# A change to a kernel

A Trainium2 kernel in raw Bass. Each change is traced through the code before it is run; then its result is given, and at the end why.

## The inputs

From the reference program:

~~~python
D_MODEL = 1024
BATCH = 1
SEQ = 128
DEPTH = 2
DEC_BATCH = 1
DEC_SEQ = 512
PAST_LEN = 128
GRID_W = 64
EPS = 1e-6
ML_HEADS = 4
ML_DIM = 64
ML_WIDTH = ML_HEADS * ML_DIM
ML_CHUNK = 128
CM_GROUPS = 4
CM_DIM = 64
CM_WIDTH = CM_GROUPS * CM_DIM
CM_CHUNK = 128
MLA_HEADS = 8
MLA_NOPE = 64
MLA_ROPE = 32
MLA_V = 64
MLA_Q_RANK = 256
MLA_KV_RANK = 256
MLA_WIDTH = MLA_HEADS * MLA_V
MLA_QBLOCK = 128
ROPE_AXIS = MLA_ROPE // 2
ROPE_THETA = 10000.0
MIX_WIDTH = ML_WIDTH + CM_WIDTH + MLA_WIDTH
IN_SPLITS = (ML_WIDTH, ML_WIDTH, ML_WIDTH, ML_WIDTH, ML_HEADS, ML_HEADS, ML_HEADS, ML_HEADS, CM_WIDTH, CM_WIDTH, MLA_Q_RANK, MLA_KV_RANK, MLA_ROPE)
IN_COLS = 4 * ML_WIDTH + 4 * ML_HEADS + 2 * CM_WIDTH + MLA_Q_RANK + MLA_KV_RANK + MLA_ROPE
PEER_HEADS = 8
PEER_NKEYS = 128
PEER_EXPERTS = PEER_NKEYS * PEER_NKEYS
PEER_DKEY = 256
PEER_TOPK = 16
PEER_TOKBLOCK = 128
kernel_name = 'hybrid_mlstm_sgu_mla_peer_diffusion_step'
~~~

The reference program's inputs, by name, type and shape:

~~~text
x_prompt: float32 [1, 128, 1024]
x_sample: float32 [1, 512, 1024]
c: float32 [1, 1024]
cache_mla_ckv: float32 [1, 2, 128, 256]
cache_mla_krope: float32 [1, 2, 128, 32]
state_mlstm_C: float32 [1, 2, 2, 4, 64, 64]
state_mlstm_n: float32 [1, 2, 2, 4, 64]
state_mlstm_m: float32 [1, 2, 2, 4]
c_ctx: float32 [1024]
norm1_g: float32 [2, 1024]
ada_w: float32 [2, 1024, 6144]
ada_b: float32 [2, 6144]
w_in: float32 [2, 1024, 2096]
mlstm_gate_b: float32 [2, 16]
cm_norm_g: float32 [2, 256]
cm_ws: float32 [2, 4, 128, 128]
cm_b: float32 [2, 4, 128]
mla_q_norm_g: float32 [2, 256]
mla_w_uq: float32 [2, 256, 768]
mla_kv_norm_g: float32 [2, 256]
mla_w_ukv: float32 [2, 256, 1024]
w_out: float32 [2, 1024, 1024]
norm2_g: float32 [2, 1024]
peer_w_q: float32 [2, 1024, 2048]
peer_subkeys: float32 [2, 2, 128, 128]
peer_u: float32 [2, 16384, 1024]
peer_v: float32 [2, 16384, 1024]
final_g: float32 [1024]
~~~

## The kernel

This version passes the check below. Parts that the changes do not touch are left out, as marked.

~~~python
import math
from contextlib import ExitStack
import numpy as np
import concourse.bass as bass
from concourse import mybir
F32 = mybir.dt.float32
F32R = mybir.dt.float32r
BF16 = mybir.dt.bfloat16
U32 = mybir.dt.uint32
ALU = mybir.AluOpType
ACT = mybir.ActivationFunctionType
AX = mybir.AxisListType
P = 128
D = 1024
# ... lines 15 to 30 left out
NKEYS = 128
# ... lines 32 to 35 left out
GB = 64
# ... lines 37 to 40 left out
TD = T - TG
NB = TD // GB
# ... lines 43 to 46 left out
BODIES = NKEYS // BODY
EXPERTS = NKEYS * NKEYS
# ... lines 49 to 59 left out
    def sem(self, name):
        if self.cleared:
            return self.cleared.pop()
        s = self.nc.alloc_semaphore(name)
        self.sems.append(s)
        return s
# ... lines 66 to 72 left out
def build_program(nc, a, o):
    K = Counts(nc)
# ... lines 75 to 90 left out
    gates_dram = nc.dram_tensor("gates_dram", [NB, P, NKEYS * GB], F32, kind="Internal").ap()
    def normalise(act, dve, pe, which, n, first=lambda: None, between=lambda t: None):
        sh, sc = 2 * which, 2 * which + 1
        xn, places = n["x_n"], n["places"]
        if act is not None:
            def high(t):
                act.wait_ge(n["ta"], t + 1)
                act.wait_ge(n["td"], t + 1)
                act.activation(n["hi"](t), n["whole"](t), ACT.Copy).then_inc(n["hs"], 1)
# ... lines 100 to 112 left out
        if dve is not None:
# ... lines 114 to 121 left out
            def low(t):
                dve.wait_ge(n["hs"], t + 1)
                dve.tensor_tensor(n["lo"](t), n["whole"](t), n["hi"](t), ALU.subtract).then_inc(n["ls"], 1)
# ... lines 125 to 152 left out
    def squares(act, sem, done, t, junk):
        act.activation(junk, x[:, t, :], ACT.Square, accum_out=ss[:, t:t + 1]).then_inc(sem, 1)
        act.wait_ge(sem, done + 1)
# ... lines 156 to 224 left out
    skT, y_gated = place(24576, ("skT", [P, 2, NKEYS], F32), ("y_gated", [P, 2, 256], F32))
# ... lines 226 to 236 left out
    topi, rest1, rest, cand = place(
        115040, ("topi", [P, NT, RH, 2, TOP], U32), ("rest1", [P, NT, NKEYS], F32), ("rest", [P, NT, NCAND], F32),
# ... lines 239 to 243 left out
    gmat, = place(88608, ("gmat", [P, 2, NKEYS, GB], F32))
    stage, hot1, hot2 = place(154656, ("stage", [P, 3, 2 * GB], F32), ("hot1", [P, HOTS, 4, NKEYS], F32),
                              ("hot2", [P, HOTS, 4, NKEYS], F32))
    iota, = place(178720, ("iota", [P, NKEYS], F32))
    v_first, = place(24576, ("v_first", [P, D], F32))
    y, v_rest = place(88608, ("y", [P, GT, D], F32), ("v_rest", [P, 3, D], F32))
    gt, v_hi, v_lo, a_hi, a_lo, dots, dots_now, u_hi = place(
        121376, ("gt", [P, 2, NB, 4, GB], F32), ("v_hi", [P, 2, D], F32R), ("v_lo", [P, 2, D], F32R),
# ... lines 252 to 268 left out
    FIRST = (0, 1, 2, 4, 8, 12, 2 * KD)
    first_mod = dict(slot=[K.sem(f"first_slot{i}") for i in range(len(FIRST) - 1)], used=K.sem("first_used"))
    with nc.Block() as block:
        @block.sync
        def _(sp):
            sp.dma_start(c_rows[:, :, :], a["c"].partition_broadcast(P)).then_inc(c_load0, 16)
            for i in range(len(FIRST) - 1):
                lo, hi = FIRST[i], FIRST[i + 1]
                sp.dma_start(first_ring[:, lo:hi, :], a["ada"][DEPTH - 1, 4 * KD + lo:4 * KD + hi].rearrange("j p d -> p j d")
# ... lines 278 to 312 left out
    K.cleared = list(K.sems)
# ... lines 314 to 327 left out
    n1 = dict(tp=K.sem("n1_psum"), ta=K.sem("n1_act"), td=K.sem("n1_dve"), rt=K.sem("n1_root"),
              xn=K.sem("n1_xn"), x_n=xn, hs=K.sem("n1_hi_ready"), ls=K.sem("n1_lo_ready"), hi=lambda t: n1_hi[:, :, t * P:(t + 1) * P], lo=lambda t: n1_lo[:, :, t * P:(t + 1) * P],
# ... lines 330 to 333 left out
    def project(l):
        def done(c):
            return NT * (c + 1) if c < CMQ else NT * CMQ + 4 * (c - CMQ + 1)
        with nc.Block() as block:
# ... lines 338 to 396 left out
            def _(act):
                def high_w(c):
                    if c >= 1:
                        act.wait_ge(w_slot[c % 2], 16 * ((c + 1) // 2))
                    if c >= 2:
                        act.wait_ge(proj_psum, done(c - 2))
# ... lines 403 to 543 left out
    def mix_and_retrieve(l):
# ... lines 545 to 560 left out
        with nc.Block() as block:
# ... lines 562 to 608 left out
            def _(pe):
# ... lines 610 to 658 left out
                def lead(n):
                    s, d, t = place_of(n)
                    span = slice(t * P, (t + 1) * P)
# ... lines 662 to 668 left out
                def middle(n):
                    s, d, t = place_of(n)
                    span = slice(t * P, (t + 1) * P)
                    pe.wait_ge(w_exp, n + 1)
                    for m in range(H):
                        hp, hh = m // 2, m % 2
                        part = slice(hp * HD, (hp + 1) * HD)
# ... lines 676 to 681 left out
                def back(n):
                    s, d, t = place_of(n)
                    span = slice(t * P, (t + 1) * P)
# ... lines 685 to 702 left out
                    for m in range(H):
                        hp, hh = m // 2, m % 2
                        h = hh * 2 + hp
                        part = slice(hp * HD, (hp + 1) * HD)
# ... lines 707 to 729 left out
                def scores(n):
                    h, t = units[n]
                    lo, hi, _ = keys(t)
# ... lines 733 to 738 left out
                    mid = min(hi, lo + 512)
                    ins = pe.matmul(ps[:, b, 0:mid - lo], q, kT[0:QK, h, lo:mid], start=True, stop=True)
                    if hi > mid:
                        ins = pe.matmul(ps[:, b + 1, 0:hi - mid], q, kT[0:QK, h, mid:hi], start=True, stop=True)
# ... lines 743 to 913 left out
            def _(act):
# ... lines 915 to 956 left out
                def exponentials(n):
                    h, t = units[n]
                    lo, hi, _ = keys(t)
# ... lines 960 to 963 left out
                    act.activation(prob[:, n % 2, 0:hi - lo],
                                   ps[:, b:b + 2, :].rearrange("p a b -> p (a b)")[:, 0:hi - lo], ACT.Exp,
                                   bias=amax[:, n % 4, 1:2], scale=SCALE, accum_out=amax[:, n % 4, 2:3]).then_inc(p_ready, 1)
                weights(0)
                for g in range(AH // 2):
                    b = 2 * (g % 2)
                    act.wait_ge(k_psum, g + 1)
                    for i in range(2):
                        part = slice(i * HD, (i + 1) * HD)
# ... lines 973 to 1120 left out
            def _(dve):
# ... lines 1122 to 1148 left out
                fwd, bwd_rows = slice(0, H), slice(32, 32 + H)
                for lo, hi in ((0, P), (P, T)):
                    dve.tensor_tensor_scan(r_b[fwd, lo:hi], one_col[fwd, :].to_broadcast([H, hi - lo]), r_f[fwd, lo:hi], 0.0, ALU.mult, ALU.add)
                    rv = slice(hi - 1, lo - 1 if lo else None, -1)
                    link(dve.tensor_tensor_scan(r_b[bwd_rows, rv], one_col[bwd_rows, :].to_broadcast([H, hi - lo]), r_f[bwd_rows, rv], 0.0,
                                                ALU.mult, ALU.add))
                link(dve.tensor_tensor(rowq[:, R_A, :], r_i[:, :], r_b[:, :], ALU.subtract))
                for lo, hi in ((0, P), (P, T)):
                    rv = slice(hi - 1, lo - 1 if lo else None, -1)
                    dve.tensor_tensor_scan(r_u[fwd, lo:hi], rowq[fwd, R_A, lo:hi], rowq[fwd, R_A, lo:hi],
                                           m0[fwd, 0:1] if lo else 0.0, ALU.max, ALU.max)
                    link(dve.tensor_tensor_scan(r_u[bwd_rows, rv], rowq[bwd_rows, R_A, rv], rowq[bwd_rows, R_A, rv],
                                                m0[bwd_rows, 0:1] if lo else 0.0, ALU.max, ALU.max))
# ... lines 1162 to 1178 left out
                for g in range(H):
                    span = slice(g * HD, (g + 1) * HD)
# ... lines 1181 to 1212 left out
                def taken(n):
# ... lines 1214 to 1219 left out
                    if s < NT - 1:
                        to = 5 if s == 0 else s + 1
                        for m in range(H):
                            hp, hh = m // 2, m % 2
                            h = hh * 2 + hp
                            part = slice(hp * HD, (hp + 1) * HD)
# ... lines 1226 to 1245 left out
                def maxima(n):
                    h, t = units[n]
                    lo, hi, _ = keys(t)
# ... lines 1249 to 1252 left out
                    link(dve.tensor_reduce(amax[:, n % 4, 0:1],
                                           ps[:, b:b + 2, :].rearrange("p a b -> p (a b)")[:, 0:hi - lo], AX.X, ALU.max))
# ... lines 1255 to 1308 left out
                def mixed_in(n):
                    c, t = out_order[n]
                    span = slice(c * 256, (c + 1) * 256)
# ... lines 1312 to 1399 left out
                                     pos12[:, :, :, :].rearrange("p n t (h s) -> p (n t) s h", **by_rank)))
                eighth, fourth, whole, start = (posw[:, n, :, :] for n in range(4))
                i_at, j_at = posf[:, 0, :, :], posf[:, 1, :, :]
                link(dve.tensor_scalar(eighth, eighth, -1.0, 0.0, ALU.add, ALU.max))
                link(dve.scalar_tensor_tensor(fourth, fourth, -6.0, eighth, ALU.add, ALU.max))
                link(dve.scalar_tensor_tensor(i_at, whole, -48.0, fourth, ALU.add, ALU.max))
                dve.tensor_scalar(eighth, i_at, 8.0, 8.0, ALU.mult, ALU.add)
                link(dve.tensor_scalar(fourth, i_at, 4.0, 24.0, ALU.mult, ALU.add))
                link(dve.scalar_tensor_tensor(eighth, i_at, 16.0, eighth, ALU.mult, ALU.min))
                link(dve.scalar_tensor_tensor(fourth, i_at, 48.0, fourth, ALU.add, ALU.min))
                link(dve.tensor_tensor(start, eighth, fourth, ALU.min))
                link(dve.tensor_tensor(j_at, whole, start, ALU.subtract))
                dve.wait_ge(gate_exp, RH)
                link(dve.tensor_reduce(gsum[:, 0, :, :].rearrange("p t h -> p (t h)"),
                                       best[:, :, :, :].rearrange("p t h s -> p (t h) s"), AX.X, ALU.add))
                dve.reciprocal(gsum[:, 1, :, :], gsum[:, 0, :, :]).then_inc(gate_sums, 1)
                flat = posf[:, :, :, :].rearrange("p a t s -> p (a t) s")
                for r in range(TOP):
                    dve.tensor_scalar(hot[:, r, :, :], flat, float(r), None, ALU.is_equal).then_inc(hot_ready, 1)
                dve.wait_ge(topf_ready, 2 * RH)
                for r in range(TOP):
                    spots = hot[:, r, :, :].rearrange("p n (s h) -> p n s h", h=RH)
                    dve.wait_ge(hot_ready, r + 1)
                    dve.tensor_tensor(spots, spots, topf[:, :, :, r, :].rearrange("p a t h -> p (a t) h").unsqueeze(2).to_broadcast([P, 2 * NT, TOP, RH]),
                                      ALU.mult).then_inc(hot_times, 1)
                dve.wait_ge(d_load, 48)
                dve.wait_ge(picked, 1)
                dve.tensor_scalar(chosen[:, :, :], ps[:, 3, 0:TG].rearrange("p (t s) -> p t s", t=GT), base[:, 0:1], None, ALU.add)
    def h_part(hl, g):
        return ((hg_hi, hg_lo) if g == 0 else (hd_hi, hd_lo))[hl]
    def h_tile(hl, t):
        if t < GT:
            return h_part(hl, 0)[:, :, t * P:(t + 1) * P]
        return h_part(hl, 1)[:, :, (t - GT) * P:(t - GT + 1) * P]
    def whole2(t):
        return norm2[:, t % 2, :].rearrange("p (k s) -> p k s", k=KD)
    out_order = [(c, t) for c in range(2) for t in range(NT)] + [
        (2, 0), (2, 1), (2, 2), (3, 0), (3, 1), (2, 3), (3, 2), (2, 4), (3, 3), (3, 4)]
    queries = [(0, 0), (1, 0), (0, 1), (1, 1)] + [(j, half) for j in range(2, 2 * RH) for half in range(2)]
    def query_at(j, half):
        return queries.index((j, half))
    d_load = K.sem("d_load")
    n2_psum = K.sem("n2_psum")
    n2_act = K.sem("n2_act")
    n2_dve = K.sem("n2_dve")
    n2_root = K.sem("n2_root")
    n2_xn = K.sem("n2_xn")
    hi_ready = K.sem("hi_ready")
    lo_ready = K.sem("lo_ready")
    pq_psum = K.sem("pq_psum")
    wq_high = K.sem("wq_high")
    wq_split = K.sem("wq_split")
    pq_taken = K.sem("pq_taken")
    sc_psum = K.sem("sc_psum")
    sc_taken = K.sem("sc_taken")
    d_chain = K.sem("d_chain")
    gate_in = K.sem("gate_in")
    gate_exp = K.sem("gate_exp")
    gate_done = K.sem("gate_done")
    top_step = K.sem("top_step")
    cand_ready = K.sem("cand_ready")
    pairs_done = K.sem("pairs_done")
    pool_chain = K.sem("pool_chain")
    topf_ready = K.sem("topf_ready")
    gate_sums = K.sem("gate_sums")
    shares_psum = K.sem("shares_psum")
    hot_ready = K.sem("hot_ready")
    hot_times = K.sem("hot_times")
    picked = K.sem("picked")
    rows_psum = K.sem("rows_psum")
    rows_back = K.sem("rows_back")
    e_load = K.sem("e_load")
    u_in = [K.sem(f"u_in{i}") for i in range(4)]
    row_in = [K.sem(f"row_in{i}") for i in range(RING)]
    staged = K.sem("staged")
    hots_ready = K.sem("hots_ready")
    hots_pool = K.sem("hots_pool")
    hots_act = K.sem("hots_act")
    far = K.sem("far")
    pool_quads = K.sem("pool_quads")
    hots_used = K.sem("hots_used")
    gm_taken = K.sem("gm_taken")
    gm_stored = [K.sem(f"gm_stored{i}") for i in range(2)]
    g_own = K.sem("g_own")
    g_part = K.sem("g_part")
    def gather(pool, n):
        table, m = ("u_rows", n) if n < GT * SLOTS else ("v_rows", n - GT * SLOTS)
# ... lines 1487 to 1492 stand in the diff
        with nc.Block() as block:
            @block.sync
            def _(sp):
                for j in range(4):
                    sp.dma_start(u_raw[:, j, :, :], a["u"][l, j]).then_inc(u_in[j], 16)
                def store(i, b):
# ... lines 1499 to 1515 stand in the diff
                    store(i, 0)
                    store(i, 1)
                store(turns - 1, 0)
                store(turns - 1, 1)
            @block.vector
            def _(dve):
                dve.wait_ge(e_load, 16)
                dve.sem_inc(staged, 1)
                with dve.Fori(0, turns) as i:
                    dve.tensor_copy(stage[:, :, :], slots[:, :, bass.ds(i * (2 * GB), 2 * GB)]).then_inc(staged, 1)
                    dve.wait_ge(staged, i + 2)
                    for q in range(2 * quads):
                        s = q % HOTS
                        dve.wait_ge(hots_used, i * (2 * quads) + q + 1)
                        for r in range(4):
                            n = q * 4 + r
                            if r == 0:
                                dve.tensor_scalar(hot2[:, s, r, :], iota[:, :], stage[:, 1, n:n + 1], None, ALU.is_equal)
                            ins = dve.tensor_scalar(hot1[:, s, r, :], iota[:, :], stage[:, 0, n:n + 1], stage[:, 2, n:n + 1],
                                                    ALU.is_equal, ALU.mult)
                        ins.then_inc(hots_ready, 1)
                    dve.wait_ge(hots_ready, i * (2 * quads) + 2 * quads)
                    dve.wait_ge(hots_pool, i * (2 * quads) + 2 * quads)
                    dve.wait_ge(hots_act, i * (2 * quads) + 2 * quads)
            @block.gpsimd
            def _(pool):
                for s in mixer_sems:
                    pool.sem_clear(s)
                pool.wait_ge(e_load, 16)
                with pool.Fori(0, turns) as i:
                    pool.wait_ge(staged, i + 2)
                    for q in range(2 * quads):
                        pool.wait_ge(hots_used, i * (2 * quads) + q + 1)
                        pool.sem_inc(pool_quads, 1)
                        for r in range(1, 3):
                            n = q * 4 + r
                            ins = pool.tensor_scalar(hot2[:, q % HOTS, r, :], iota[:, :], stage[:, 1, n:n + 1], None, ALU.is_equal)
                        ins.then_inc(hots_pool, 1)
                for n in range(PER):
                    gather(pool, n)
            @block.tensor
            def _(pe):
                pe.sem_inc(hots_used, HOTS)
                with pe.Fori(0, turns) as i:
                    for q in range(2 * quads):
                        s = q % HOTS
                        pe.wait_ge(hots_ready, i * (2 * quads) + q + 1)
                        pe.wait_ge(hots_pool, i * (2 * quads) + q + 1)
                        pe.wait_ge(hots_act, i * (2 * quads) + q + 1)
                        pe.wait_ge(gm_taken, i * (2 * quads) + q + 1)
                        for r in range(4):
                            ins = pe.matmul(ps[:, q % 8, r * P:(r + 1) * P], hot2[:, s, r, :], hot1[:, s, r, :], start=True, stop=True)
                        ins.then_inc(hots_used, 1)
                pe.wait_ge(gm_taken, turns * 2 * quads + 1)
                for _ in range(4):
                    pe.matmul(ps[:, 0, :], hot2[:, 0, 0, :], hot1[:, 0, :, :].rearrange("p a b -> p (a b)"), start=True, stop=True)
            @block.scalar
            def _(act):
                act.sem_inc(gm_taken, 8)
                act.sem_inc(gm_stored[0], 16)
                act.sem_inc(gm_stored[1], 16)
                act.wait_ge(e_load, 16)
                with act.Fori(0, turns) as i:
                    def gather(n):
                        b, q = n // quads, n % quads
                        if q == 0:
                            act.wait_ge(gm_stored[b], i * 16 + 16)
                        act.wait_ge(hots_used, i * (2 * quads) + n + 1 + HOTS)
                        act.activation(gmat[:, 1 - b, :, q * 4:(q + 1) * 4], ps[:, n % 8, :].rearrange("p (t k) -> p k t", t=4),
                                       ACT.Copy).then_inc(gm_taken, 1)
                    act.wait_ge(staged, i + 2)
                    for q in range(2 * quads):
                        row = hot2[:, q % HOTS, 3, :]
                        act.wait_ge(hots_used, i * (2 * quads) + q + 1)
                        act.activation(row, iota[:, :], ACT.Square, bias=stage[:, 1, q * 4 + 3:q * 4 + 4], scale=-1.0).then_inc(far, 1)
                        if q >= 2:
                            gather(q - 2)
                        act.wait_ge(far, i * (2 * quads) + q + 1)
                        act.activation(row, row, ACT.Relu, bias=one_col[:, 0:1], scale=-1.0).then_inc(hots_act, 1)
                    gather(2 * quads - 2)
                    gather(2 * quads - 1)
    K.cleared = list(mixer_sems)
    v_in = [K.sem(f"v_in{i}") for i in range(4)]
    g_in = [K.sem(f"g_in{i}") for i in range(2)]
    u_high = K.sem("u_high")
    u_split = K.sem("u_split")
    v_high = K.sem("v_high")
    v_split = K.sem("v_split")
    hid_psum = K.sem("hid_psum")
    hid_act = K.sem("hid_act")
    gated = K.sem("gated")
    a_high = K.sem("a_high")
    a_ready = K.sem("a_ready")
    out_psum = K.sem("out_psum")
    row_used = K.sem("row_used")
    dots_done = K.sem("dots_done")
    dots_act = K.sem("dots_act")
    weights_now = K.sem("weights_now")
    f_chain = K.sem("f_chain")
    x_done = K.sem("x_done")
    f_squares = K.sem("f_squares")
    out_tile = K.sem("out_tile")
    w_first = K.sem("w_first")
    late_sems = u_in + row_in + gm_stored + [g_load] + [
        s for s in mixer_sems if s not in K.cleared] + K.sems[K.sems.index(gm_stored[1]) + 1:]
    early_sems = [s for s in K.sems if s not in late_sems and s not in mixer_sems]
    rested_sems = [s for s in late_sems if s not in row_in and s is not g_load]
    DOT_BODIES = BODIES // 2
    DOTS = GT * SLOTS
    def v_raw(b):
        return v_first[:, :] if b % 4 == 0 else v_rest[:, b % 4 - 1, :]
    def experts(l):
        with nc.Block() as block:
            @block.sync
            def _(sp):
                def load_u(g, b):
                    sp.wait_ge(u_split, g * BODY + b - 3)
                    sp.dma_start(u_raw[:, b % 4, :, :], a["u"][l, g * BODY + b]).then_inc(u_in[b % 4], 16)
                def load_v(g, b):
                    if b >= 4 or not isinstance(g, int):
                        sp.wait_ge(v_split, g * BODY + b - 3)
                    sp.dma_start(v_raw(b), a["v"][l, g * BODY + b]).then_inc(v_in[b % 4], 16)
                def load_g(g, q):
                    sp.wait_ge(gated, g * BODY + 4 * q - 4)
                    sp.dma_start(gt[:, q % 2, :, :, :].rearrange("p b k t -> p b (k t)"),
                                 gates_dram[:, :, bass.ds((g * BODY + 4 * q) * GB, 4 * GB)].rearrange("b p n -> p b n")
                                 ).then_inc(g_in[q % 2], 16)
                def body(g, last=False):
                    for b in range(BODY):
                        if not last or b < 4:
                            load_u(g, b + 4)
# ... lines 1647 to 1655 stand in the diff
                body(BODIES - 1, last=True)
                sp.wait_ge(hid_psum, NKEYS + 2)
                sp.dma_start(w_raw[0], a["w_first"][l]).then_inc(w_first, 16)
                sp.wait_ge(w_first, 16)
            @block.tensor
            def _(pe):
                pe.sem_inc(hid_psum, 2)
                pe.sem_inc(out_psum, 4)
                def hidden(g, b):
                    pe.wait_ge(u_split, g * BODY + b + 1)
                    if not isinstance(g, int) or g * BODY + b >= 2:
                        pe.wait_ge(a_ready, g * BODY + b - 1)
                    for k in range(KD):
                        for n, (wl, hl) in enumerate(PASSES):
                            ins = pe.matmul(ps[:, b % 2, 0:TD], (u_hi, u_lo)[wl][:, b % 2, k, :], (hd_hi, hd_lo)[hl][:, k, :],
                                            start=(k == 0 and n == 0), stop=(k == KD - 1 and n == 2))
                    ins.then_inc(hid_psum, 1)
                def outputs(g, b, first=False, last=False):
                    pe.wait_ge(v_split, g * BODY + b + 1)
                    pe.wait_ge(a_ready, g * BODY + b + 1)
                    for t in range(NT - GT):
                        for n, (al, vl) in enumerate(PASSES):
                            for half in range(2):
                                ins = pe.matmul(ps[:, 2 + 2 * t + half, :], (a_hi, a_lo)[al][:, b % 4, t * P:(t + 1) * P],
                                                (v_hi, v_lo)[vl][:, b % 2, half * 512:(half + 1) * 512],
                                                start=(first and n == 0), stop=(last and n == 2))
                        if last:
                            ins.then_inc(out_tile, 1)
                    if not last:
                        ins.then_inc(out_psum, 1)
                def body(g, first=False, last=False):
                    for b in range(BODY):
                        if not last or b < BODY - 2:
                            hidden(g, b + 2)
                        outputs(g, b, first=first and b == 0, last=last and b == BODY - 1)
                for k in range(KD):
                    pe.matmul(ps[:, 7, 0:TD], hd_hi[:, 0, 0:P], hd_hi[:, k, :], start=True, stop=True)
                hidden(0, 0)
                hidden(0, 1)
                body(0, first=True)
                with pe.Fori(1, BODIES - 1) as i:
                    body(i)
                body(BODIES - 1, last=True)
            @block.scalar
            def _(act):
                def high_u(g, b):
                    act.wait_ge(u_in[b % 4], g * 32 + b // 4 * 16 + 16)
                    act.wait_ge(hid_psum, g * BODY + b + 1)
                    act.activation(u_hi[:, b % 2, :, :], u_raw[:, b % 4, :, :], ACT.Copy).then_inc(u_high, 1)
                def high_v(g, b):
                    act.wait_ge(v_in[b % 4], g * 32 + b // 4 * 16 + 16)
                    act.wait_ge(out_psum, g * BODY + b + 3)
                    act.activation(v_hi[:, b % 2, :], v_raw(b), ACT.Copy).then_inc(v_high, 1)
                def body(g, last=False):
                    for b in range(BODY):
                        act.wait_ge(hid_psum, g * BODY + b + 3)
                        act.activation(ps[:, b % 2, 0:TD], ps[:, b % 2, 0:TD], ACT.Gelu_apprx_tanh).then_inc(hid_act, 1)
                        if not last or b < BODY - 2:
                            high_u(g, b + 2)
                        act.wait_ge(gated, g * BODY + b + 1)
                        act.wait_ge(out_psum, g * BODY + b + 1)
                        act.activation(a_hi[:, b % 4, :], ps[:, b % 2, 0:TD], ACT.Copy).then_inc(a_high, 1)
                        high_v(g, b)
                high_u(0, 0)
                high_u(0, 1)
                with act.Fori(0, DOT_BODIES) as i:
                    body(i)
                act.wait_ge(dots_done, DOT_BODIES)
                act.activation(dots[:, :, :], dots[:, :, :], ACT.Gelu_apprx_tanh).then_inc(dots_act, 1)
                with act.Fori(DOT_BODIES, BODIES - 1) as i:
                    body(i)
                body(BODIES - 1, last=True)
                act.activation(rstd[:, 14:15], one_col[:, :], ACT.Sqrt)
                for t in range(NT):
                    act.wait_ge(x_done, t + 1)
                    squares(act, f_squares, t, t, picked_rows[:, 2 + t, :])
            @block.gpsimd
            def _(pool):
                for n in range(PER, RING):
                    gather(pool, n)
                for j in range(NKEYS):
                    for n in range(RING + PER * j, min(RING + PER * (j + 1), 2 * DOTS)):
                        pool.wait_ge(row_used, n - RING + 1)
                        gather(pool, n)
                    for s in early_sems[2 * j:2 * j + 2]:
                        pool.sem_clear(s)
                pool.wait_ge(row_used, 2 * DOTS)
                for s in row_in:
                    pool.wait_ge(s, 16 * (2 * DOTS // RING))
                for s in row_in:
                    pool.dma_reset(range(s.num, s.num + 1))
                    pool.sem_clear(s)
                pool.wait_ge(x_done, 1)
                pool.sem_clear(g_load)
            @block.vector
            def _(dve):
                link = chain_of(dve, f_chain)
                def low_u(g, b):
                    dve.wait_ge(u_high, g * BODY + b + 1)
                    dve.tensor_tensor(u_lo[:, b % 2, :, :], u_raw[:, b % 4, :, :], u_hi[:, b % 2, :, :],
# ... lines 1756 to 1764 stand in the diff
                def low_a(g, b):
                    dve.wait_ge(a_high, g * BODY + b + 1)
                    dve.tensor_tensor(a_lo[:, b % 4, :], ps[:, b % 2, 0:TD], a_hi[:, b % 4, :], ALU.subtract).then_inc(a_ready, 1)
                def low_v(g, b):
                    dve.wait_ge(v_high, g * BODY + b + 1)
                    dve.tensor_tensor(v_lo[:, b % 2, :], v_raw(b), v_hi[:, b % 2, :], ALU.subtract).then_inc(v_split, 1)
                def dot(g, m):
                    row = picked_rows[:, m % RING, :]
                    dve.wait_ge(row_in[m % RING], g * (16 * BODY * PER // RING) + m // RING * 16 + 16)
                    dve.tensor_tensor_reduce(row, row, h2rows[:, m % GT, :], 1.0, 0.0, ALU.mult, ALU.add,
                                             dots_now[:, m % GT, m // GT:m // GT + 1]).then_inc(row_used, 1)
                def weigh(g, m):
                    row, to = picked_rows[:, m % RING, :], y[:, m % GT, :]
                    dve.wait_ge(row_in[m % RING], g * (16 * BODY * PER // RING) + m // RING * 16 + 16)
                    dve.wait_ge(row_used, g * (BODY * PER) + m - GT + 1)
                    dve.scalar_tensor_tensor(to, row, dots_now[:, m % GT, m // GT:m // GT + 1], to, ALU.mult, ALU.add).then_inc(row_used, 1)
                def body(g, picked_row, last=False):
                    for b in range(BODY):
                        gate(g, b)
                        picked_row(g, PER * b)
                        if not last or b < BODY - 2:
                            low_u(g, b + 2)
                        low_a(g, b)
                        picked_row(g, PER * b + 1)
                        picked_row(g, PER * b + 2)
                        low_v(g, b)
                        picked_row(g, PER * b + 3)
                each = BODY * PER // GT
                with dve.Fori(0, DOT_BODIES) as i:
                    body(i, dot)
                    dve.wait_ge(row_used, i * (BODY * PER) + BODY * PER)
                    dve.tensor_copy(dots[:, :, bass.ds(i * each, each)], dots_now[:, :, :]).then_inc(dots_done, 1)
                    dve.wait_ge(dots_done, i + 1)
                dve.wait_ge(gm_stored[1], 16 * (NB // 2) + 32)
                link(dve.memset(y[:, :, :], 0.0))
                dve.wait_ge(dots_act, 1)
                link(dve.tensor_tensor(dots[:, :, :], dots[:, :, :], gates[:, :, :], ALU.mult))
                def weights(i):
                    dve.wait_ge(row_used, i * (BODY * PER) + DOTS)
                    dve.tensor_copy(dots_now[:, :, :], dots[:, :, bass.ds(i * each, each)]).then_inc(weights_now, 1)
                    dve.wait_ge(weights_now, i + 1)
                with dve.Fori(0, BODIES - DOT_BODIES - 1) as i:
                    weights(i)
                    body(i + DOT_BODIES, weigh)
                weights(BODIES - DOT_BODIES - 1)
                body(BODIES - 1, weigh, last=True)
                dve.wait_ge(row_used, 2 * DOTS)
                dve.wait_ge(g_load, 16)
                for t in range(NT):
                    which = gate2[:, (0 if t == 0 else 1), :]
                    if t < GT:
                        add = y[:, t, :]
                        link(dve.tensor_tensor(add, add, which, ALU.mult))
                    else:
                        add = picked_rows[:, t % 2, :]
                        dve.wait_ge(out_tile, t - GT + 1)
                        at = 2 + 2 * (t - GT)
                        link(dve.tensor_tensor(add, ps[:, at:at + 2, :].rearrange("p a b -> p (a b)"), which, ALU.mult))
                    dve.tensor_tensor(x[:, t, :], x[:, t, :], add, ALU.add).then_inc(x_done, 1)
    with nc.Fori(0, DEPTH) as l:
        layer(l)
    fg = sb("fg", [P, D])
    f_load = nc.alloc_semaphore("f_load")
    f_sq = nc.alloc_semaphore("f_sq")
    f_norm = nc.alloc_semaphore("f_norm")
    f_out = nc.alloc_semaphore("f_out")
    with nc.Block() as block:
        @block.sync
        def _(sp):
            sp.dma_start(fg[:, :], a["final_g"].partition_broadcast(P)).then_inc(f_load, 16)
            for t in range(NT):
                sp.wait_ge(f_norm, t + 2)
                sp.dma_start(o["y"][t * P:(t + 1) * P, :], x[:, t, :]).then_inc(f_out, 16)
            sp.wait_ge(f_out, 16 * NT)
        @block.scalar
        def _(act):
            act.activation(rstd[:, 0:NT], ss[:, 0:NT], ACT.Sqrt, bias=eps_col[:, 0:1], scale=1.0 / D).then_inc(f_sq, 1)
        @block.vector
        def _(dve):
            dve.wait_ge(f_sq, 1)
# ... lines 1845 to 1851 left out
def constants():
# ... lines 1853 to 1868 left out
    return {
        "ident": eye, "units2": np.stack([NKEYS * eye, eye], axis=1).astype(bf16), "ident_b": eye.astype(bf16), "maskb": np.tile(maskb, (1, 1, H)).astype(bf16), "sel8": sel8, "cos_sin": cos_sin,
        "iota": np.tile(np.arange(NKEYS, dtype=f), (P, 1)),
    }
def blocks(w, width):
# ... lines 1874 to 1879 left out
def lay_out(x_prompt, x_sample, c, cache_mla_ckv, cache_mla_krope, state_mlstm_C, state_mlstm_n, state_mlstm_m,
# ... lines 1881 to 1904 left out
    return {
# ... lines 1906 to 1910 left out
        "w_in": blocks(np.concatenate([mk, mv, mo, cu, cv, cq, ckv, mq, w_small], axis=-1), 256),
        "w_first": np.roll(blocks(mk, 256)[:, 0], -1, axis=0),
# ... lines 1913 to 1919 left out
        "w_out": blocks(w_out, 256), "wq": blocks(peer_w_q, 128),
        "skT": peer_subkeys.transpose(0, 3, 1, 2),
        "u": peer_u.reshape(L, NKEYS, NKEYS, KD, P).transpose(0, 1, 4, 3, 2),
        "v": peer_v.reshape(L, NKEYS, NKEYS, D),
# ... lines 1924 to 1946 left out
~~~

## The check

Each version is built for the chip and then run in the instruction-level simulator with its race detector on. The run must end, and the outputs must be finite and agree with the reference within bounds. A version can fail by a data race, a semaphore race, a deadlock, NaN or inf, wrong values, a read of memory that it has not written, or a refusal by the build. The simulator fills memory that was never written with NaN and refuses most reads of bytes that still belong to an earlier tile. The race detector takes semaphore waits and drains, with what follows from them, as order. Queue order serves between TensorE's matmuls and transposes, except in the row-tile case below; on another engine it does not order a compute instruction's write after an earlier compute instruction's read, whatever the distance. It also counts as data races, when nothing orders them, two engines on one PSUM bank and 32-partition quadrant, reads included; two matmuls from different row tiles of one tiling mode into one bank and quadrant; and two Pool instructions in which different Q7 cores both read or both write the same 16 partitions, the cores being counted from each operand's start partition. A wait on an engine's compute instruction covers its earlier compute instructions. Most reads of SBUF or PSUM bytes last written under another tensor's name are refused, padding included.

## Change 1, to the kernel above

~~~diff
--- before.py
+++ after.py
@@ -1487,6 +1487,11 @@
         pool.indirect_dma_start(picked_rows[:, n % RING, :], None, a[table],
                                 bass.IndirectOffsetOnAxis(ap=chosen[:, m % GT, m // GT:m // GT + 1], axis=0)
                                 ).then_inc(row_in[n % RING], 16)
+    def first_gates(sp, q):
+        sp.dma_start(gt[:, q, 0:NB - 1, :, :].rearrange("p b k t -> p b (k t)"),
+                     gates_dram[0:NB - 1, :, 4 * q * GB:4 * (q + 1) * GB].rearrange("b p n -> p b n")
+                     ).then_inc(g_in[q], 16)
+        sp.dma_start(gt[:, q, NB - 1, :, :], gmat[:, 0, 4 * q:4 * q + 4, :]).then_inc(g_own, 16)
     def gate_matrices(l):
         quads = GB // 4
         turns = NB // 2
@@ -1499,17 +1504,7 @@
                     sp.wait_ge(gm_taken, i * (2 * quads) + (b + 1) * quads + 8)
                     if b == 1 and isinstance(i, int):
                         sp.wait_ge(gm_stored[0], 16 * turns + 16)
-                        sp.wait_ge(staged, turns + 1)
-                        for q in range(2):
-                            blocks = slice(4 * q, 4 * q + 4)
-                            sp.dma_start(gt[:, q, 0:NB - 1, :, :].rearrange("p b k t -> p b (k t)"),
-                                         gates_dram[0:NB - 1, :, 4 * q * GB:4 * (q + 1) * GB].rearrange("b p n -> p b n")
-                                         ).then_inc(g_in[q], 16)
-                            sp.dma_start(gt[:, q, NB - 1, :, :], gmat[:, 0, blocks, :]).then_inc(g_own, 16)
-                        sp.dma_start(v_first[:, :], a["v"][l, 0]).then_inc(v_in[0], 16)
-                        for (lo, hi), done in (((32, 80), g_part), ((0, 32), gm_stored[1]), ((80, NKEYS), gm_stored[1])):
-                            sp.dma_start(gates_dram[NB - 1, :, lo * GB:hi * GB],
-                                         gmat[:, 0, lo:hi, :].rearrange("p a b -> p (a b)")).then_inc(done, 16)
+                        first_gates(sp, 0)
                         return
                     sp.dma_start(gates_dram[i * 2 + b], gmat[:, 1 - b, :, :].rearrange("p a b -> p (a b)")).then_inc(gm_stored[b], 16)
                 with sp.Fori(0, turns - 1) as i:
@@ -1647,9 +1642,16 @@
                             load_v(g, b + 4)
                         if b % 4 == 3 and not last:
                             load_g(g, 2 + b // 4)
+                def last_gates(lo, hi):
+                    return sp.dma_start(gates_dram[NB - 1, :, lo * GB:hi * GB], gmat[:, 0, lo:hi, :].rearrange("p a b -> p (a b)"))
+                load_v(0, 0)
+                last_gates(32, 80).then_inc(g_part, 16)
+                first_gates(sp, 1)
                 sp.wait_ge(g_part, 16)
                 for b in range(1, 4):
                     load_v(0, b)
+                last_gates(0, 32).then_inc(gm_stored[1], 16)
+                last_gates(80, NKEYS).then_inc(gm_stored[1], 16)
                 sp.wait_ge(gm_stored[1], 16 * (NB // 2) + 32)
                 with sp.Fori(0, BODIES - 1) as i:
                     body(i)
@@ -1756,9 +1758,11 @@
                                       ALU.subtract).then_inc(u_split, 1)
                 low_u(0, 0)
                 low_u(0, 1)
-                dve.wait_ge(g_own, 32)
+                dve.wait_ge(g_own, 16)
                 def gate(g, b):
                     dve.wait_ge(g_in[b // 4], g * 16 + 16)
+                    if b == 4:
+                        dve.wait_ge(g_own, 32)
                     dve.wait_ge(hid_act, g * BODY + b + 1)
                     at = ps[:, b % 2, 0:TD].rearrange("p (b t) -> p b t", t=GB)
                     dve.tensor_tensor(at, at, gt[:, b // 4, :, b % 4, :], ALU.mult).then_inc(gated, 1)
~~~

### Trace

1. The diff, hunk by hunk.
- Hunk A adds `first_gates(sp, q)`. It makes two DMAs: gates_dram blocks 0..NB-2 into `gt[:, q, 0:NB-1]` with `g_in[q]` +16, and gmat slot 0 keys 4q..4q+3 into `gt[:, q, NB-1]` with `g_own` +16.
- Hunk B, in the last store of `gate_matrices`, drops the `staged` wait, the q=1 gate loads, the `v_first` load and the three stores of block NB-1. It keeps `first_gates(sp, 0)`.
- Hunk C, on the sync queue of `experts`, issues `load_v(0, 0)`, keys 32..79 to DRAM (`g_part`), `first_gates(sp, 1)`, the `g_part` wait, the v loads 1..3, then keys 0..31 and 80..127 (`gm_stored[1]`).
- Hunk D changes the vector wait from `g_own` 32 to `g_own` 16 and adds a wait for `g_own` 32 in `gate` at b == 4.

2. Sizes. Output tiles of `experts` use banks `2 + 2 * (t - GT)` up to 7, and NT is 5 from the tile list, so GT = 2, TD = 384, NB = 6, turns = 3, quads = 16. `gmat` starts at 88608. One slot is 128*64*4 = 32768 bytes, so slot 0 is 88608..121375 and slot 1 is 121376..154143. `gt` is 2*6*4*64*4 = 12288 bytes from 121376, inside gmat slot 1. `y` is 8192 bytes, 88608..96799, which is keys 0..31 of slot 0. `v_rest` is 12288 bytes, 96800..109087, keys 32..79. `v_first` is 24576..28671.

3. Does the write of `gt` in `first_gates(sp, 0)` still wait for the readers and writers of gmat slot 1? Slot 1 holds even blocks and is read by the stores on `gm_stored[0]`. That semaphore starts at 16 and three stores bring it to 64. The line `sp.wait_ge(gm_stored[0], 16 * turns + 16)` asks for 64, its full total, so all three have landed. The q = 1 half, moved later on the same sync engine, stands behind the same wait.

4. Are DRAM blocks 0..4 complete when they are read? Blocks 0, 2, 4 are covered by step 3. Blocks 1 and 3 are on `gm_stored[1]`, 16 + 32 = 48. In turn i = 2, `gather` at q == 0 for b = 1 waits `gm_stored[1]` 2*16+16 = 48, and the sync engine then waits for `gm_taken` 64 + 32 + 8 = 104, which is every gather: 8 initial plus 96. The read is ordered by that chain.

5. What did the removed `staged` wait protect? It asked for turns + 1 = 4, the last copy out of `slots`. The only early write that could need it was `v_first`, and that has moved to the next block. For the DMA that remains, the `gm_taken` wait implies that ScalarE passed its own `staged` wait in turn 2. As for `v_first` in `experts`, the vector engine waited `staged` i + 2 and issued its whole stream in the earlier block; `u_hi` and the other overlays likewise start in `experts` with no wait of their own. The block's closing code is not printed.

6. Does `load_v(0, 1)` overwrite gmat keys still to be stored? `last_gates(32, 80)` is the sole increment of `g_part`, and `sp.wait_ge(g_part, 16)` stands before v loads 1..3, which cover exactly those bytes. The q = 1 copy reads keys 4..7 only, bytes 89632..90655, outside `v_rest`.

7. Does the memset of `y` hit keys 0..31 before they are read? It follows `gm_stored[1]` 16*3 + 32 = 80: initial 16, two stores, two partial stores, a full total. The `g_own` readers of keys 0..7 are covered by the vector wait for 32 in trip 0, b = 4. This place is ordered.

8. Reload of `gt`. `load_g(g, 2)` waits gated 8g+4 and `load_g(g, 3)` waits gated 8g+8. The second comes after gate b = 4 in trip 0, hence after `g_own` 32 and `g_in[1]` 16. In trip 1, `g_in[0]` must be 32 and has one load in flight at a time. `gates_dram[NB-1]` is read by those loads only after the sync engine's 80. No fault here.

9. Can the new vector wait `g_own >= 16` be met by the wrong increments? There are two increments of 16. The first is from `gt[:, 0, NB-1] <- gmat`, issued at the end of `gate_matrices`. The second is from `gt[:, 1, NB-1] <- gmat`, issued in `experts`. Between the two issues the sync engine executes `load_v(0, 0)`, `last_gates(32, 80)` and the q = 1 `g_in[1]` DMA. None is a wait, and no line waits for `g_own` 16 before the second issue. `sp.wait_ge(g_part, 16)` comes after it and concerns another DMA.

10. Might queue order rescue it? The Trainium skill's DMA page says a DMA's 16 increments come one by one from SDMA engines that finish independently, that completion is not FIFO per issuing engine, and that two DMAs in flight on one semaphore let a wait for the first pass on the second's early increments. With 128 partitions each copy runs on 16 engines. Engines 0..7 may post twice while 8..15 post nothing: the count is 16 and half of `gt[:, 0, 5]` is stale.

11. Might the block boundary rescue it? A barrier of engines does not wait for the landing of this DMA of the sync engine. The code itself lets DMAs cross it and waits later, as before the change with `g_part` and `g_own` 32. Nothing printed makes the first copy land before the second is issued. `g_in[0]` counts a DMA issued before this copy, so its wait adds nothing.

12. Consequence in the code. The vector engine reads `gt[:, 0, :, 0, :]`, block 5 included, at gate b = 0 with only `g_own` 16 and `g_in[0]` 16. Before the change the wait was 32, the sum of both, which no partial mix can reach. The added wait for 32 at b == 4 is sound, but it is too late for b = 0..3.

13. Weighing. Store, overlay and reload orders hold. The one open place is the intermediate threshold 16 on a semaphore with two unordered DMAs in flight. The wait can be met by different increments on any schedule as the detector sees it, and the unordered read of `gt` follows from it. The forecast is a report of a semaphore race, with a data race on `gt` as the second possibility.

Verdict before the run: it fails with a semaphore race (chance of passing: 10 in 100).

### Result

The version failed with a semaphore race.

~~~text
SemaphoreRace: DVE (I-13403) waits for semaphore $244 g_own >= 16, which can be met by SP (I-8371) (incremented it to 16) and also by SP (I-9554) (incremented it to 32): on hardware the wait may pass after either.
~~~

## Trying a fix

Steps 9 to 12 found it: the message's DVE I-13403 is the new `g_own` 16 wait, SP I-8371 the q = 0 copy, SP I-9554 the q = 1 copy. The second increment must be ordered after the first; an SP wait does so without another semaphore.

~~~diff
--- before.py
+++ after.py
@@ -1647,4 +1647,5 @@
                 load_v(0, 0)
                 last_gates(32, 80).then_inc(g_part, 16)
+                sp.wait_ge(g_own, 16)
                 first_gates(sp, 1)
                 sp.wait_ge(g_part, 16)
~~~

SP now sees the first copy's full 16 before it issues the second, so the second increment follows the one counted by the vector wait. Counts stay 16 and 32, and the first copy depends on nothing in this block, so no deadlock arises. Waits on `g_in`, `v_in` and `gm_stored` count ordered increments or full totals. What remains is a fault hidden in left-out overlays or semaphore clears, perhaps around the moved `v_first` load; that looks unlikely. Chance of passing: 88 in 100.

The patched version passed the check.

The run confirms that no race or other fault remains in the check; the patched version was not run on a chip. The patch cures the fault: the second increment can start only after the first copy has landed. It gives up an overlap, since all of `first_gates(sp, 1)`, its `g_in[1]` load included, and the later SP work now stand behind that copy. A wait directly before the q = 1 copy from `gmat` would spare that load. The order after the first increment is not the only cure, as the "must" above suggests: the second copy could also be ordered after the vector engine's wait, or be counted on a semaphore of its own.

## Why change 1 failed

An increment that a wait did not count is safe when it is ordered after the wait, or after the increments that the wait counted; the second copy had neither order. Before the change `dve.wait_ge(g_own, 32)` asked for both copies' full sum. A chip could be harmed: the gate at b = 0 reads block `NB - 1` of `gt[:, 0]`, which may be partly stale (not run).

The trace in hindsight. The trace's forecast was right, by the true cause. Step 9 decided it, finding no wait between the two issues.

Step 5 has a side error: `u_hi` is said to start in `experts` "with no wait of their own". `high_u(0, 0)` waits for `u_in[0]` at 16 and `hid_psum` at 1, though the second is met at once by `pe.sem_inc(hid_psum, 2)`. Its account of what the `staged` wait protected also rests on unprinted placements and block closing.

Step 11 leaned on unseen barrier behaviour. The result settles that doubt: nothing there kept the second increment from meeting the wait. The data race on `gt` named in step 13 would follow from the same wait, and the check of the patched version reported none.

To carry over. When a wait asks for less than the total of several DMAs on one semaphore, check that each DMA it does not count is issued only after that wait has passed, or after the DMAs it counts are known to have landed. Otherwise add a wait that gives one of these orders, or use separate semaphores.
